# A change to a kernel

A Trainium2 kernel in raw Bass. Each change is traced through the code before it is run; then its result is given, and at the end why.

## The inputs

From the reference program:

~~~python
D_MODEL = 1024
BATCH = 1
SEQ = 256
DEPTH = 2
GRID_W = 64
CTX_LEN = 256
EPS = 1e-6
POOL_WINDOWS = (2, 4, 8, 16)
POOL_GROUPS = 4
POOL_GROUP_DIM = D_MODEL // 16
POOL_WIDTH = POOL_GROUPS * POOL_GROUP_DIM
SGU_CHUNK = 128
SGU_HEADS = 4
SGU_HEAD_DIM = D_MODEL // 16
SGU_WIDTH = SGU_HEADS * SGU_HEAD_DIM
NA_HEAD_DIM = 64
NA_HEADS = D_MODEL // 128
NA_WIDTH = NA_HEADS * NA_HEAD_DIM
NA_KH = 8
NA_KW = 16
ROPE_THETA = 10000.0
N_BRANCH = 3
D_FF = 4 * D_MODEL
P_END = POOL_WIDTH
U_END = P_END + SGU_WIDTH
VS_END = U_END + SGU_WIDTH
Q_END = VS_END + NA_WIDTH
K_END = Q_END + NA_WIDTH
V_END = K_END + NA_WIDTH
PROJ_COLS = V_END + N_BRANCH * D_MODEL
SPLIT_POINTS = (P_END, U_END, VS_END, Q_END, K_END, V_END)
N_MIXERS = 3
D_FF_2 = 4 * D_MODEL
NORM_EPS = 1e-6
ROPE_BASE = 10000.0
A_HEADS = 8
A_DQK = D_MODEL // (2 * A_HEADS)
A_DV = D_MODEL // A_HEADS
A_CHUNK = 128
A_IN = 2 * A_HEADS * A_DQK + A_HEADS * A_DV + D_MODEL + 4 * A_HEADS
SWA_HEADS = 16
def setup_inputs(seed=0):
    out = dict(first_inputs(seed))
    for name, value in second_inputs(seed + 1).items():
        if name != "x":
            out[name + "_2"] = value
    return out
def setup_inputs(seed=0):
    import zlib
    import numpy as np
    out = dict(_drawn_inputs(seed))
    spreads = {}
    factors = {'na_rpb': 7.042,
     'norm_mix_2': 6.592,
     'norm_ffn_2': 4.599,
     'mlstm_head_norm_2': 8.0,
     'swa_sink_2': 8.0,
     'final_norm_2': 2.797}
    for name, (base, spread) in spreads.items():
        noise = np.random.default_rng([zlib.crc32(name.encode()), seed]).standard_normal(out[name].shape)
        drawn = base * np.exp(spread * noise) if base else spread * noise
        out[name] = jnp.asarray(drawn.astype(out[name].dtype))
    for name, factor in factors.items():
        out[name] = (out[name] * factor).astype(out[name].dtype)
    return out
~~~

## The kernel

This version passes the check below. Parts that the changes do not touch are left out, as marked.

~~~python
from contextlib import ExitStack
import numpy as np
import concourse.bass as bass
from concourse import mybir
F32 = mybir.dt.float32
F32R = mybir.dt.float32r
ALU = mybir.AluOpType
ACT = mybir.ActivationFunctionType
AX_X = mybir.AxisListType.X
P = 128
D = 1024
KC = D // P
LAT = 256
CTX = 256
ALL = LAT + CTX
# ... lines 16 to 19 left out
HD = 64
QSCALE = HD ** -0.5
RPB_H, RPB_W = 15, 31
LN_EXP = "natural_log_exp_and_others"
# ... lines 24 to 29 stand in the diff
V_COND = 0
V_BMOD = V_COND + 2 * KC * 2
V_N1 = V_BMOD + 4 * 48
# ... lines 33 to 36 left out
V_GB = V_HN + MH
# ... lines 38 to 43 left out
def make_plan():
    phases = []
    hunits = []
    bank_of, nth = [], []
# ... lines 48 to 57 left out
    def phase(kind, tiles=(), units=0, mods=(), per=1, twice=(), at=None, splits=0, extra=None, banks=(0, 1, 2, 3), halves=(), spread=False, **kw):
        ph = dict(kind=kind, norm=n["norm"], head=n["head"], x=n["x"], s=n["s"], u=n["u"], mu=n["mu"], **kw)
        mods = list(mods)
        steps, rest = [], None
        for i, e in enumerate(tiles):
            st = dict(i=i, s=n["s"] if e is not None else None, u=n["u"], units=e or 0, mods=[], modu=None, modkey=None, parts=[], late=False,
                      half=i in halves, extra=(extra or {}).get(i, ()))
            n["s"] += e is not None
            add_units((e or 0) + len(st["extra"]), banks)
            if at is None or i in at:
                count = 2 if i in twice else per
                st["mods"], mods = mods[:count], mods[count:]
            st["parts"] = [(key, range(2 if spread else 4)) for key in st["mods"]]
            if rest is not None:
                st["parts"].append((rest, range(2, 4)))
            rest = st["mods"][-1] if spread and st["mods"] else None
            full = [key for key, ks in st["parts"] if key[2] and ks[-1] == 3]
            assert len(full) < 2 or kind == "mod0"
            if full:
                st["modu"], st["modkey"] = n["mu"], full[0]
                n["mu"] += 1
            steps.append(st)
        assert not mods and rest is None
        add_units(units, banks)
        n["x"] += splits
        ph.update(steps=steps, end=n["u"])
        if kind == "to_h":
# ... lines 85 to 90 stand in the diff
            n["sq"] += ph["squares"] != "first"
            n["sq7"] += ph["squares"] != "first"
        phases.append(ph)
        return ph
    def blocks(layer, first, last):
        return [(layer, b, half) for b in range(first, last) for half in range(2)]
# ... lines 97 to 101 left out
    for layer in range(4):
        block, l = layer // 2, layer % 2
        cols = ALL if l == 0 else LAT
        nt = cols // P
        base = dict(layer=layer, block=block, l=l, cols=cols)
# ... lines 107 to 109 left out
        n["norm"] += 1
        if block == 0:
            phase("b1_in", tiles=(nt, 2, nt, 2, 2, 2, 2, 4, 4), extra=small,
                  mods=blocks(0, 4, 8) if l == 0 else (), at=range(1, 9), **base)
            if layer == 1:
                phase("load_ctx", block=1)
# ... lines 116 to 125 stand in the diff
            phase("to_h", tiles=(2,) * 4, src="m", gate=2, name="m_out", **base)
        else:
            turns = lambda *cs: tuple(("rope", c) for c in cs)
            phase("s_in", tiles=(2, 2, 2, 4, 2), extra={2: turns(0, 1), 3: turns(8, 9), 4: turns(2, 3)}, **base)
            phase("s_heads", tiles=(2,), extra={0: turns(4, 5, 6, 7)}, banks=(0,), **base)
            n["head"] += 8
            k = n["turn"] % 4
# ... lines 133 to 150 stand in the diff
def build(nc, io):
    plan, bank_of, nth = make_plan()
    ctx = ExitStack()
    with ctx:
        def sb(name, shape, dtype=F32):
            return ctx.enter_context(nc.sbuf_tensor(name, shape, dtype))
        def sem(name):
            return ctx.enter_context(nc.semaphore(name))
        ring = sb("ring", [P, SLOTS, TILE])
        w_h = sb("w_h", [P, 2, TILE], F32R)
        w_l = sb("w_l", [P, 2, TILE], F32R)
        h = sb("h", [P, KC, ALL])
        with nc.sbuf_tensor("hid", [P, 32, 512], F32) as hid:
# ... lines 164 to 170 stand in the diff
        windows = sb("windows", [P, MH, RPB_WIN])
        with nc.sbuf_tensor("x0_h", [P, 4, 512], F32R) as x0_h, nc.sbuf_tensor("x0_l", [P, 4, 512], F32R) as x0_l:
            pass
        mask_r = x0_l[:, 3, :].rearrange("p (q n) -> p q n", q=2)
        ident_r = x0_l[:, 2, LAT:LAT + P]
        work = sb("work", [P, 6, 1024])
        scr = work[:, 1:3, :].rearrange("p b (q n) -> p b q n", q=2)
        pt = work[:, 0:4:3, :].rearrange("p b (q k n) -> p b q k n", q=2, k=4)
        aux = sb("aux", [P, A_SIZE])
        ident = sb("ident", [P, P])
        unit = sb("unit", [P, 5])
        final_w = sb("final_w", [P, KC])
        mean_d = unit[:, 1:2].broadcast_to([P, P])
# ... lines 184 to 186 left out
        mod = sb("mod", [P, 2, 48, 2])
        gain = sb("gain", [P, 2, 2, KC, 2])
# ... lines 189 to 206 left out
        PS = ctx.enter_context(nc.psum_tensor("PS", [P, 8, 512], F32))
# ... lines 208 to 213 left out
        gate = big[:, 12:16, :]
# ... lines 215 to 239 left out
        ssum = pt[:, 0, 0, :, :].rearrange("p b n -> p (b n)")
        nrm = scr[:, 1, :, :]
        weighted = (sqb[:, 0, 0:LAT], sqb[:, 1, 0:LAT], nrm[:, 1, 0:LAT])
        rs = pt[:, 1, 0, :, :].rearrange("p b n -> p (b n)")
# ... lines 244 to 249 left out
        s_mcol = sem("mod_columns_ready")
# ... lines 251 to 265 left out
        s_unit = sem("unit_done")
        s_free = [sem(f"bank_evacuated_{i}") for i in range(4)]
        s_silu = sem("silu_ready")
        s_silu_a = sem("silu_sigmoid")
        s_sq = sem("square_sum_ready")
        s_sqm = sem("mean_square_done")
        s_rstd = sem("inverse_deviation_ready")
        s_sq7 = sem("last_square_ready")
# ... lines 274 to 278 left out
        s_fsum = sem("final_squares_summed")
        s_fmean = sem("final_mean_square_done")
# ... lines 281 to 286 stand in the diff
        s_ff = sem("hidden_ready")
        s_bias = sem("bias_ready")
# ... lines 289 to 336 left out
        def view8(t):
            return t.rearrange("p (k n) -> p k n", k=8)
# ... lines 339 to 350 left out
        for ph in plan:
# ... lines 352 to 407 left out
        tiles, split_raw, mod_raw = [], {}, {}
# ... lines 409 to 420 left out
                    what, count = "mod", 1 + sum(x[0] == "mod" for x in tiles)
# ... lines 422 to 433 left out
        for ph in plan:
# ... lines 435 to 447 left out
        for ph in plan:
# ... lines 449 to 472 left out
        for ph in plan:
# ... lines 474 to 487 left out
        def wait_units(eng, n):
            for b in range(4):
                done = bank_of[:n].count(b)
                if done > 0:
                    eng.wait_ge(s_free[b], done)
        def wait_unit(eng, u):
            eng.wait_ge(s_free[bank_of[u]], nth[u] + 1)
        def norm_item(ph, j):
            parts = segs(ph["width"])
# ... lines 497 to 502 stand in the diff
            return sq_[:, c, :] if c < 8 else sk[:, c - 8, 0:LAT]
        def unit_parts(ph, i):
# ... lines 505 to 507 left out
            return pair, slice(c0 + P * qt, c0 + P * qt + P), slice(c0, ALL), tiles
# ... lines 509 to 533 left out
        mod_unit_of = {st["modkey"][:2]: st["modu"] for ph in plan for st in ph["steps"] if st["modkey"]}
        summed = {}
        for ph in plan:
# ... lines 537 to 540 left out
        before = None
        for ph in plan:
# ... lines 543 to 644 left out
        def _(pe):
            pe.wait_ge(s_vec, 48)
            def tile(st):
                pe.wait_ge(s_wl, 2 * st["s"] + 1)
                return w_h[:, st["s"] % 2, :], w_l[:, st["s"] % 2, :]
            def second_half(st):
                pe.wait_ge(s_wl, 2 * st["s"] + 2)
            def bank(u):
                if nth[u] > 0:
                    pe.wait_ge(s_free[bank_of[u]], nth[u])
                return PS[:, bank_of[u], :]
            def product(out, stat, mov, start, stop):
                kw = dict(skip_group_check=True)
                nc.tensor.matmul(out, stat[0], mov[0], start=start, stop=False, **kw)
                nc.tensor.matmul(out, stat[0], mov[1], start=False, stop=False, **kw)
                return nc.tensor.matmul(out, stat[1], mov[0], start=False, stop=stop, **kw)
# ... lines 661 to 670 left out
            def tokm(st, u, w, tt):
# ... lines 672 to 677 left out
                mm.then_inc(s_unit, 1)
            def both_parts(form, st, w, j, k):
                n = form.get("n", 256)
                if form["stays"]:
                    stat = [form.get("view", view8)(x)[:, k, P * j:P * j + P] for x in w]
                    mov = [x[:, k, 0:n] for x in (a_h, a_l)]
                    return (stat[0], mov[0]), (stat[1], mov[0]), (stat[0], mov[1])
                stat = [x[:, k, P * j:P * j + P] for x in (a_h, a_l)]
                mov = [view8(x)[:, k, :] for x in w]
                return (stat[0], mov[0]), (stat[0], mov[1]), (stat[1], mov[0])
            def first_tiles(need, *tiles):
                ws = [tile(st) for st, _ in tiles]
                outs = [[bank(st["u"] + j)[:, 0:form.get("n", 256)] for j in range(st["units"])] for st, form in tiles]
                def chunk(i, k):
                    st, form = tiles[i]
                    kw = dict(skip_group_check=True)
                    pe.wait_ge(s_xh, need + k + 1)
                    if k == KC // 2:
                        second_half(st)
                    for j in range(st["units"]):
                        a, b, _ = both_parts(form, st, ws[i], j, k)
                        nc.tensor.matmul(outs[i][j], a[0], a[1], start=(k == 0), stop=False, **kw)
                        nc.tensor.matmul(outs[i][j], b[0], b[1], start=False, stop=False, **kw)
                    pe.wait_ge(s_xl, need + k + 1)
                    for j in range(st["units"]):
                        c = both_parts(form, st, ws[i], j, k)[2]
                        mm = nc.tensor.matmul(outs[i][j], c[0], c[1], start=False, stop=(k == KC - 1), **kw)
                        if k == KC - 1:
                            mm.then_inc(s_unit, 1)
                joint = range(KC // 2) if len(tiles) == 2 else ()
                for k in joint:
                    for i in range(2):
                        chunk(i, k)
                for i, (st, _) in enumerate(tiles):
# ... lines 712 to 717 stand in the diff
            def row_products(st):
                for key in st["mods"]:
                    w, b, half = view4(raw_slot(pe, mod_raw[key])), key[1], key[2]
# ... lines 721 to 732 left out
            def first_squares():
# ... lines 734 to 737 left out
                mm.then_inc(s_sqm, 1)
            def mod_unit(st, columns=None):
                if st["modu"] is None or by_dots(st["modkey"]):
                    return
                key = st["modkey"]
                pe.wait_ge(s_mtile, mod_count[key])
                if st["modu"]:
                    pe.wait_ge(s_mcol, columns or st["modu"])
                for s in range(mod_vectors(st["modkey"])):
                    for c in range(4):
                        mm = nc.tensor.transpose(PS[:, 6 + s, P * c:P * c + P], acc_of(key)[:, s, P * c:P * c + P], ident[:, :])
                mm.then_inc(s_mcsum, 1)
# ... lines 750 to 759 left out
                tiles = s_in["steps"] if c not in (6, 7) else ph["steps"]
# ... lines 761 to 765 left out
            def small_unit(ph, u, what, i):
# ... lines 767 to 780 left out
                elif what == "wp":
                    wait_unit(pe, ph["steps"][4]["u"] + 2 + i)
                    wp = aux[:, A_WP + P * i:A_WP + P * i + P]
                    nc.tensor.matmul(bank(u)[:, 0:cols], wp, pooled[:, i, 0:cols],
                                     start=True, stop=True).then_inc(s_unit, 1)
                else:
# ... lines 787 to 801 left out
                    mm.then_inc(s_unit, 1)
            for ph in plan:
                kind, u = ph["kind"], ph["u"]
                cols = ph.get("cols")
                if kind == "mod0":
# ... lines 807 to 814 left out
                    mod_unit(b3, columns=1)
                    nc.tensor.transpose(PS[0:32, 5, 0:P], silu[:, :, :, :].rearrange("p b k v -> p (b k v)"), ident[:, :]
                                        ).then_inc(s_srow, 1)
# ... lines 818 to 824 stand in the diff
                            pe.wait_ge(s_sqctx, 1)
                            nc.tensor.matmul(PS[:, 5, 0:CTX], mean_d, ssum[:, LAT:ALL], start=True, stop=True
                                             ).then_inc(s_sqmc, 1)
                            w = LAT
                        pe.wait_ge(s_sq, ph["sq"] + 1)
                        nc.tensor.matmul(PS[:, 4, 0:w], mean_d, ssum[:, 0:w], start=True, stop=False)
                        pe.wait_ge(s_sq7, ph["sq7"] + 1)
                        nc.tensor.matmul(PS[:, 4, 0:w], mean_d, nrm[:, 0, 0:w], start=False, stop=True
                                         ).then_inc(s_sqm, 1)
# ... lines 834 to 838 left out
                elif kind == "b1_in":
                    steps = ph["steps"]
                    tok, chans = dict(stays=False), dict(stays=True, n=cols)
# ... lines 842 to 845 left out
                    for i, st in list(enumerate(steps))[1 + ph["l"]:]:
# ... lines 847 to 849 left out
                        for j in range(st["units"]):
                            if i in (2, 7, 8):
                                tokm(st, u + j, w, j)
                            else:
                                fm(st, u + j, w, slice(P * j, P * j + P), from_a, ALL if i >= 5 else cols)
# ... lines 855 to 857 left out
                        for e, (what, j) in enumerate(st["extra"]):
                            small_unit(ph, u + st["units"] + e, what, j)
# ... lines 860 to 867 stand in the diff
                            fm(st, st["u"] + c, w, slice(P * c, P * c + P), from_a, cols)
                        mod_unit(st)
                elif kind in ("mix", "post"):
# ... lines 871 to 1196 left out
        def _(act):
            act.wait_ge(s_vec, 48)
            steps = [0]
            def step(ins):
                steps[0] += 1
                ins.then_inc(s_act, 1)
                act.wait_ge(s_act, steps[0])
# ... lines 1204 to 1210 left out
            def round_w(n):
                if n >= NSPLIT or n < rounded[0]:
                    return
                rounded[0] = n + 1
                raw = raw_slot(act, split_raw[n])
                if n >= 2:
                    act.wait_ge(*release[n - 2])
                for c in split_cols(n):
                    nc.scalar.activation(w_h[:, n % 2, c], raw[:, c], ACT.Copy).then_inc(s_wh, 1)
            def round_half(n, i):
                rounded[0] = n + i
                raw = raw_slot(act, split_raw[n])
                act.wait_ge(*release[n - 2])
                c = split_cols(n)[i]
                nc.scalar.activation(w_h[:, n % 2, c], raw[:, c], ACT.Copy).then_inc(s_wh, 1)
# ... lines 1226 to 1230 left out
            def round_hidden(ph, g):
# ... lines 1232 to 1237 left out
                nc.scalar.activation(hidden_pair(g)[0][:, :, 0:cols],
                                     hid[:, 4 * (g % 8):4 * (g % 8) + 4, 0:cols], ACT.Copy).then_inc(s_xh, 1)
            def rounded_norm(ph, j):
                k, parts = norm_item(ph, j)
                act.wait_ge(s_nrm, ph["nrm"] + j + 1)
                for s, c in parts:
# ... lines 1244 to 1249 stand in the diff
            for b in range(2):
                c0 = V_COND + b * 2 * KC
# ... lines 1252 to 1254 left out
            for ph in plan:
                kind, u = ph["kind"], ph["u"]
                cols = ph.get("cols")
                if kind == "mod0":
                    def copy_rows(i):
                        act.wait_ge(s_mtpe, 2 * i + 2)
                        nc.scalar.activation(mod_rows[:, i, :], PS[0:2, i, :], ACT.Copy).then_inc(s_mrow, 1)
# ... lines 1262 to 1264 left out
                    act.wait_ge(s_sqm, 1)
                    inverse_root(rs[:, 0:ALL], PS[:, 4, 0:ALL]).then_inc(s_rstd, 1)
# ... lines 1267 to 1269 left out
                elif kind == "norm":
                    n0 = ph["norm"]
                    w = ph["width"]
                    first = ph["squares"] == "first"
# ... lines 1274 to 1281 left out
                    if ph["squares"] == "joined":
                        act.wait_ge(s_sqmc, 1)
                        inverse_root(rs[:, LAT:ALL], PS[:, 5, 0:CTX]).then_inc(s_rctx, 1)
                        act.wait_ge(s_sqm, n0 + 1)
                        inverse_root(rs[:, 0:LAT], PS[:, 4, 0:LAT], unit[:, 4:5]).then_inc(s_rstd, 1)
                    elif not first:
                        act.wait_ge(s_sqm, n0 + 1)
                        inverse_root(rs[:, 0:w], PS[:, 4, 0:w]).then_inc(s_rstd, 1)
                    which, b = ph["which"], ph["block"]
                    if not ph["final"]:
                        act.wait_ge(s_mcol, mod_unit_of[ph["layer"], 6 * which + 3] + 1)
                    for k in range(0 if ph["final"] else KC):
# ... lines 1294 to 1299 stand in the diff
                        if ph["l"] == 0 and i == 3:
                            act.wait_ge(s_srow, 1)
                            step(nc.scalar.activation(silu_rows, PS[0:32, 5, 0:P], ACT.Copy))
# ... lines 1303 to 1312 left out
                        for j in range(st["units"]):
# ... lines 1314 to 1319 left out
                            elif i in (3, 4):
                                act.wait_ge(s_unit, u + j + 1)
                                nc.scalar.activation(
                                    qT[:, 2 * (i - 3) + j, 0:cols].rearrange("p (q n) -> p q n", n=P)[:, :, ::-1],
                                    PS[:, bank_of[u + j], 0:cols].rearrange("p (q n) -> p q n", n=P), ACT.Copy,
                                    scale=QSCALE).then_inc(s_free[bank_of[u + j]], 1)
                            elif i >= 7:
                                copy_unit(u + j, v_tm[:, j, 256 * (i - 7):256 * (i - 7) + 256], slice(0, 256))
# ... lines 1328 to 1333 stand in the diff
                elif kind == "to_h" and ph["src"] == "ff":
# ... lines 1335 to 1342 stand in the diff
                    nc.scalar.preload_act_table_set(EXP_TANH)
                    def exps(i):
# ... lines 1345 to 1349 left out
                        for a in range(2):
                            ins = nc.scalar.activation(scr[:, 0, a, 0:nk], PS[:, 4 + a, 0:nk], ACT.Exp,
                                                       bias=nmax[:, x % 2, a:a + 1],
# ... lines 1353 to 1397 left out
                elif kind == "post":
                    def round_y(c):
# ... lines 1400 to 1403 left out
                        nc.scalar.activation((m_h if c < 4 else a_h)[:, c, 0:cols], yT[:, c, 0:cols], ACT.Copy,
                                             scale=0.5).then_inc(s_xh, 1)
# ... lines 1406 to 1415 left out
                elif kind == "m_in":
                    for i, st, u in steps_of(ph):
# ... lines 1418 to 1433 left out
                        if i == 0:
                            act.wait_ge(s_unit, u + 1)
                            for j in range(4):
                                ins = nc.scalar.activation(G[:, j, :], PS[32 * j:32 * j + MH, bank_of[u], :], ACT.Identity,
                                                           bias=vec[32 * j:32 * j + MH, V_GB:V_GB + 1])
                            ins.then_inc(s_free[bank_of[u]], 1)
                            wait_unit(act, u)
                        for j in range(st["units"] if 1 <= i < 5 else 0):
                            copy_unit(u + j, (mq if i < 3 else mk)[:, 2 * ((i - 1) % 2) + j, :], slice(0, 512),
                                      scale=1.0 if i < 3 else QSCALE)
# ... lines 1444 to 1561 left out
        def _(dve):
            dve.wait_ge(s_vec, 48)
            steps = [0]
            def step(ins):
                steps[0] += 1
                ins.then_inc(s_dve, 1)
                dve.wait_ge(s_dve, steps[0])
# ... lines 1569 to 1573 left out
            def split_w(n):
                if n >= NSPLIT or n < split[0]:
                    return
                split[0] = n + 1
                for i, c in enumerate(split_cols(n)):
                    dve.wait_ge(s_wh, 2 * n + i + 1)
                    if n >= 2:
                        dve.wait_ge(*release[n - 2])
                    V.tensor_tensor(w_l[:, n % 2, c], ring[:, slot_of[split_raw[n]], c],
                                    w_h[:, n % 2, c].bitcast(F32), ALU.subtract).then_inc(s_wl, 1)
            def split_half(n, i):
                split[0] = n + i
                c = split_cols(n)[i]
                dve.wait_ge(s_wh, 2 * n + i + 1)
                V.tensor_tensor(w_l[:, n % 2, c], ring[:, slot_of[split_raw[n]], c],
                                w_h[:, n % 2, c].bitcast(F32), ALU.subtract).then_inc(s_wl, 1)
# ... lines 1590 to 1644 left out
            def mod_columns(st):
# ... lines 1646 to 1667 left out
                if b in (3, 9):
                    which = 0 if b == 3 else 1
# ... lines 1670 to 1699 left out
            def rotate(ph, u, c):
# ... lines 1701 to 1707 left out
                dve.wait_ge(s_unit, u + 1)
                V.tensor_tensor(tmp, tiles_of(PS[:, bank_of[u], 0:LAT]), sin, ALU.mult)
                step(V.tensor_tensor(x, x, cos, ALU.mult))
                V.tensor_tensor(x, x, tmp, ALU.add).then_inc(s_free[bank_of[u]], 1)
                wait_unit(dve, u)
            def sine_part(u, r):
                dve.wait_ge(s_unit, u + 1)
                if r >= 2:
                    dve.wait_ge(s_rot, r - 1)
                V.tensor_tensor(turned[:, r % 2, :], PS[:, bank_of[u], 0:LAT], aux[:, A_ROPE + LAT:A_ROPE + 2 * LAT],
                                ALU.mult).then_inc(s_free[bank_of[u]], 1)
# ... lines 1719 to 1737 left out
            def rest_norm(ph, j):
                k, parts = norm_item(ph, j)
                dve.wait_ge(s_xh, ph["x"] + j + 1)
                for s, c in parts:
                    ins = V.scalar_tensor_tensor(
                        out=a_l[:, k, c], in0=nrm[:, j % 2, c],
# ... lines 1744 to 1749 stand in the diff
                    scaled(ph, KC + j + 1)
                    rest_norm(ph, KC + j)
                    rest_norm(ph, KC + j + 1)
            def normed_gate_input(ph):
# ... lines 1754 to 1758 left out
                sq = pt[:, 0, :, :, :].rearrange("p a b n -> p (a b n)").rearrange("p (t n) -> p t n", t=4)[:, 0:nt, :]
# ... lines 1760 to 1766 left out
                V.tensor_tensor(x, x, inv.unsqueeze(2).broadcast_to([P, nt, 256]), ALU.mult).then_inc(s_sgu, 1)
            def small_unit(ph, u, what, c):
# ... lines 1769 to 1772 left out
                elif what == "wp":
                    dve.wait_ge(s_unit, u + 1)
# ... lines 1775 to 1777 left out
                    V.scalar_tensor_tensor(out=m_l[:, c, 0:cols], in0=src, scalar=vec[:, v:v + 1],
                                           in1=hi.bitcast(F32), op0=ALU.mult, op1=ALU.subtract
                                           ).then_inc(s_free[bank_of[u]], 1)
                else:
                    dve.wait_ge(s_unit, u + 1)
# ... lines 1783 to 1793 left out
            for ph in plan:
# ... lines 1795 to 1800 left out
                    mod_tile(b3["mods"][0], b3, [None, None])
                    mod_columns(b1)
                    mod_tile(b3["mods"][1], b3, [None, None])
# ... lines 1804 to 1809 left out
                elif kind == "norm":
                    n0, w = ph["norm"], ph["width"]
                    first = ph["squares"] == "first"
                    if not ph["final"] and not first:
                        split_w(ph["s"] + 1)
                    if ph["squares"] == "joined":
                        dve.wait_ge(s_mcol, mod_unit_of[2, 3] + 1)
                        step(V.tensor_tensor(gain[:, 0, 0, :, 0], gain[:, 0, 0, :, 0], vec[:, V_FIN:V_FIN + KC], ALU.mult))
                        dve.wait_ge(s_rctx, 1)
                    dve.wait_ge(s_rstd, n0 + 1)
                    if not ph["final"]:
                        dve.wait_ge(s_mcol, mod_unit_of[ph["layer"], 6 * ph["which"] + 3] + 1)
                    if ph["final"]:
# ... lines 1823 to 1827 left out
                        V.scalar_tensor_tensor(out=h[:, KC - 1, 0:LAT], in0=h[:, KC - 1, 0:LAT], scalar=last_gain,
                                               in1=rs[:, 0:LAT], op0=ALU.mult, op1=ALU.mult).then_inc(s_fin, 1)
# ... lines 1830 to 1832 left out
                    for k in range(KC):
                        rest_norm(ph, k)
                        if k + 2 < KC:
                            scaled(ph, k + 2)
                        if first and k == 0:
# ... lines 1838 to 1843 stand in the diff
                            context_norm(plan[plan.index(ph) - 1], CTX_CHUNKS[i])
                        if ph["l"] == 1 and i == 2:
# ... lines 1846 to 1855 left out
                elif kind == "mix":
                    n = len(ph["heads"])
                    tiles, per = ph["steps"], n // 4
                    s0, lat0 = ph["s"], n - 8
                    def rowmax(i):
# ... lines 1861 to 1864 left out
                        if nk == ALL:
                            dve.wait_ge(s_bias, nbias(ph, i - lat0) + 1)
                            add = bias[:, :, LAT * (i % 2):LAT * (i % 2) + LAT]
# ... lines 1868 to 1932 left out
                elif kind == "post":
# ... lines 1934 to 1941 left out
                    for i, st, u in steps_of(ph):
# ... lines 1943 to 1945 left out
                        for j in range(4 if i >= 3 else 0):
                            c = 4 * (i - 3) + j
                            wait_unit(dve, gate_unit(c))
                            dve.wait_ge(s_unit, u + j + 1)
                            gt, y = gate_a[:, c, 0:cols], yT[:, c, 0:cols]
                            V.scalar_tensor_tensor(out=gt, in0=gt, scalar=1.0, in1=PS[:, bank_of[u + j], 0:cols],
                                                   op0=ALU.add, op1=ALU.mult).then_inc(s_free[bank_of[u + j]], 1)
                            if c >= 4:
                                wait_unit(dve, u + j)
                                dve.wait_ge(s_ys, KC * ph["l"] + c + 1)
                                V.tensor_tensor(y, y, gt, ALU.add).then_inc(s_y47, 1)
# ... lines 1957 to 1959 left out
                elif kind == "to_h":
                    dve.wait_ge(s_mcol, mod_unit_of[ph["layer"], 2 * ph["gate"] + 1] + 1)
                    if ph["src"] == "m":
                        dve.wait_ge(s_hfin, KC)
                    if ph["src"] == "ff" and ph["layer"] == 1:
# ... lines 1965 to 1973 stand in the diff
                            for s, cc in segs(cols):
                                ins = V.scalar_tensor_tensor(
                                    out=h[:, c, cc], in0=PS[:, bank_of[u + j], cc],
                                    scalar=mod[:, ph["layer"] % 2, 8 * ph["gate"] + c, s:s + 1],
                                    in1=h[:, c, cc], op0=ALU.mult, op1=ALU.add)
                            ins.then_inc(s_free[bank_of[u + j]], 1)
                            if ph["src"] == "ff" and ph["layer"] == 1:
                                wait_unit(dve, u + j)
# ... lines 1982 to 1993 stand in the diff
                elif kind == "m_in":
                    def scan_rows(d):
# ... lines 1996 to 2173 left out
                def step(ins):
                    steps[0] += 1
                    ins.then_inc(s_pool, 1)
                    pool.wait_ge(s_pool, steps[0])
# ... lines 2178 to 2320 left out
    for base in (0, HD):
# ... lines 2322 to 2358 left out
    for cc, cx in (("c", "c_ctx"), ("c_2", "c_ctx_2")):
# ... lines 2360 to 2401 left out
~~~

## The check

Each version is built for the chip and then run in the instruction-level simulator with its race detector on. The run must end, and the outputs must be finite and agree with the reference within bounds. A version can fail by a data race, a semaphore race, a deadlock, NaN or inf, wrong values, a read of memory that it has not written, or a refusal by the build. The simulator fills memory that was never written with NaN and refuses most reads of bytes that still belong to an earlier tile.

## Change 1, to the kernel above

~~~diff
--- before.py
+++ after.py
@@ -24,6 +24,8 @@
 EXP_TANH = "exp_and_others"
 RPB_WIN = 5 * RPB_W + GRID
 SLOTS = 4
+RAW_FIRST = (0, 1, 2, 3)
+URAW = ALL + 2
 TILE = 2048
 MH = 8
 MDV = D // MH
@@ -85,6 +87,7 @@
             hunits[:] = [st["u"] + c for st in steps for c in range(st["units"])]
         if kind == "norm":
             ph["hunits"] = list(hunits)
+            ph["raw"] = False
             ph["squares"] = {0: "first", 4: "joined"}.get(n["norm"], "layer")
             ph["sq"], ph["sq7"], ph["nrm"] = n["sq"], n["sq7"], n["nrm"]
             n["nrm"] += KC * ph["passes"]
@@ -116,10 +119,9 @@
             heads = ([("ctx", h) for h in range(8)] if l == 0 else []) + [("lat", h) for h in range(8)]
             phase("mix", tiles=(2, 2, 4) * 4 + (2,), halves=(2, 5, 8, 11), banks=(0, 1, 2), heads=heads, **base)
             n["head"] += len(heads)
-            phase("post", tiles=(2, 2, 2, 4, 4), splits=KC, mods=blocks(0, 8, 9) if l == 0 else (),
+            phase("post", tiles=(2, 2, 2, 4, 4), splits=KC, mods=blocks(0, 8, 10) if l == 0 else (),
                   heads=heads, **base)
-            phase("to_h", tiles=(2,) * 4, src="y", gate=2, name="w_o",
-                  mods=blocks(0, 9, 10) if l == 0 else (), **base)
+            phase("to_h", tiles=(2,) * 4, src="y", gate=2, name="w_o", **base)
         elif l == 0:
             phase("m_in", tiles=(1,) + (2,) * 4 + (4,), halves=(0,), mods=blocks(2, 9, 10), at=(3, 4), **base)
             phase("m_heads", tiles=(2, 4, 2, 4, 2, 4, 2), banks=(0, 1, 2), splits=KC, **base)
@@ -133,18 +135,20 @@
             phase("to_h", tiles=(2,) * 4, src="attn", gate=2, name="s_out",
                   banks=tuple((2, 3, 0, 1)[(j - k) % 4] for j in range(4)), **base)
         phase("norm", final=False, which=1, width=cols, passes=1, splits=KC, **base)
+        phases[-1]["raw"] = layer in RAW_FIRST
         n["norm"] += 1
         spread = layer == 1
         in_ff1, at1, in_ff2, at2 = {
-            0: (blocks(0, 10, 12) + blocks(1, 0, 8), range(16), blocks(1, 8, 12) + blocks(2, 2, 5) + blocks(2, 0, 2), range(16)),
-            1: (blocks(2, 5, 7) + [(2, 7, 0)], range(1, 15, 3), [(2, 7, 1)] + blocks(2, 8, 9), range(0, 9, 4)),
-            2: (blocks(2, 10, 12) + blocks(3, 0, 6), range(16), blocks(3, 6, 12), range(12)),
+            0: (blocks(0, 10, 12) + blocks(1, 0, 8), range(2, 16), blocks(1, 8, 12) + blocks(2, 2, 5) + blocks(2, 0, 2), range(16)),
+            1: (blocks(2, 5, 7) + [(2, 7, 0)], range(2, 15, 3), [(2, 7, 1)] + blocks(2, 8, 9), range(0, 9, 4)),
+            2: (blocks(2, 10, 12) + blocks(3, 0, 6), range(2, 16), blocks(3, 6, 12), range(12)),
             3: ((), (), (), ())}[layer]
-        phase("ff1", tiles=(2,) * 16, mods=in_ff1, at=at1, twice=(3, 7, 11, 15) if layer == 0 else (), spread=spread, **base)
+        phase("ff1", tiles=(2,) * 16, mods=in_ff1, at=at1, twice={0: (3, 5, 7, 9, 11, 13), 2: (5, 11)}.get(layer, ()), spread=spread, **base)
         phase("to_h", tiles=((0,) * 7 + (4,)) * 2, splits=16, mods=in_ff2, at=at2, twice=(2, 6) if layer == 0 else (), spread=spread, src="ff", gate=5, name="ff2", **base)
         if layer == 0:
             phases[-1]["steps"][-1]["late"] = True
         if layer == 3:
+            assert all(ph["raw"] for ph in phases if ph["kind"] == "norm" and ph["which"] == 1 and ph["layer"] in RAW_FIRST)
             phase("norm", final=True, which=2, width=LAT, passes=1, **base)
             n["norm"] += 1
     return phases, bank_of, nth
@@ -164,7 +168,11 @@
             pass
         m_h = sb("m_h", [P, KC, 512], F32R)
         m_l = sb("m_l", [P, KC, 512], F32R)
+        with nc.sbuf_tensor("raw_h", [P, KC, URAW], F32R) as raw_h, nc.sbuf_tensor("raw_l", [P, KC, URAW], F32R) as raw_l:
+            pass
         big = sb("big", [P, 16, 512])
+        sb("raw_tail", [P, 32])
+        shifted = sb("shifted", [P, 4, 2])
         a_h = sb("a_h", [P, KC, 512], F32R)
         a_l = sb("a_l", [P, KC, 512], F32R)
         bias = sb("bias", [P, 2, 512])
@@ -281,6 +289,9 @@
         s_frs = sem("final_inverse_deviation_ready")
         s_hfin = sem("latents_final_normed")
         s_nrm = sem("normed_ready")
+        s_rawh = sem("unnormed_rounded")
+        s_rawl = sem("unnormed_split")
+        s_scaledu = sem("unit_scaled_by_deviation")
         s_dve = sem("dve_step")
         s_act = sem("act_step")
         s_pool = sem("pool_step")
@@ -497,6 +508,14 @@
             return j % KC, (parts if ph["passes"] == 1 else parts[j // KC:j // KC + 1])
         def segs(width):
             return [(0, slice(0, LAT))] + ([(1, slice(LAT, ALL))] if width == ALL else [])
+        def raw_count(ph):
+            return (KC + 1) * sum(layer in RAW_FIRST for layer in range(ph["layer"]))
+        def raw_units(ph):
+            return 4 * sum(layer < ph["layer"] for layer in RAW_FIRST)
+        def raw_cols(s):
+            return slice(0, LAT) if s == 0 else slice(LAT + 2, ALL + 2)
+        def norm_after(ph):
+            return plan[plan.index(ph) + 1]
         def rope_chunk(ph, c):
             if ph["block"] == 0:
                 return (qT if c < 4 else kT)[:, c % 4, 0:LAT]
@@ -712,6 +731,29 @@
                     for k in range(len(joint), KC):
                         chunk(i, k)
                     mod_unit(st)
+            def raw_tiles(ph, tiles):
+                n0, norm = raw_count(ph), plan[plan.index(ph) - 1]
+                w, wide = norm["width"], norm["width"] == ALL
+                for i, st in enumerate(tiles):
+                    ws = tile(st)
+                    outs = [bank(st["u"] + c)[:, 0:LAT + 2] for c in range(2)]
+                    for k in range(KC):
+                        if k == KC // 2:
+                            second_half(st)
+                        pe.wait_ge(s_rawl, n0 + k + 2)
+                        for c in range(2):
+                            stat = [view8(x)[:, k, P * c:P * c + P] for x in ws]
+                            mm = product(outs[c], stat, [x[:, k, 0:LAT + 2] for x in (raw_h, raw_l)], k == 0, k == KC - 1)
+                            if wide:
+                                mm = product(PS[:, 5 + i, LAT * c:LAT * c + LAT], stat,
+                                             [x[:, k, LAT + 2:ALL + 2] for x in (raw_h, raw_l)], k == 0, k == KC - 1)
+                            if k == KC - 1:
+                                mm.then_inc(s_unit, 1)
+                        if i == 0 and k == (1 if wide else 2):
+                            pe.wait_ge(s_sq7, norm["sq7"] + 1)
+                            nc.tensor.matmul(PS[:, 4, 0:w], mean_d, nrm[:, 0, 0:w], start=True, stop=True
+                                             ).then_inc(s_sqm, 1)
+                    mod_unit(st)
             def stay_awake(n, spare_bank=7):
                 for _ in range(n):
                     nc.tensor.transpose(PS[:, spare_bank, 0:P], ident[:, :], ident[:, :])
@@ -818,7 +860,7 @@
                     pe.wait_ge(s_const, CONST)
                 elif kind == "norm":
                     w = ph["width"]
-                    if ph["squares"] == "first":
+                    if ph["squares"] == "first" or ph["raw"]:
                         pass
                     else:
                         if ph["squares"] == "joined":
@@ -860,8 +902,13 @@
                         mod_unit(st)
                 elif kind == "ff1":
                     steps, chans = ph["steps"], dict(stays=True, n=cols)
-                    together = 2 if ph["l"] == 1 else 1
-                    first_tiles(ph["x"] - KC, *((st, chans) for st in steps[:together]))
+                    together = 2 if ph["l"] == 1 or ph["layer"] in RAW_FIRST else 1
+                    if ph["layer"] in RAW_FIRST:
+                        raw_tiles(ph, steps[:together])
+                        first_tiles(ph["x"] - KC, (steps[together], chans))
+                        together += 1
+                    else:
+                        first_tiles(ph["x"] - KC, *((st, chans) for st in steps[:together]))
                     for st in steps[together:]:
                         w = tile(st)
                         for c in range(2):
@@ -1244,6 +1291,26 @@
                     ins = nc.scalar.activation(a_h[:, k, c], nrm[:, j % 2, c], ACT.Identity,
                                                bias=mod[:, ph["layer"] % 2, 24 * ph["which"] + k, s:s + 1])
                 ins.then_inc(s_xh, 1)
+            def round_raw(ph, c):
+                if c == 0:
+                    act.wait_ge(s_mcol, mod_unit_of[ph["layer"], 9] + 1)
+                wait_unit(act, ph["steps"][c // 2]["u"] + c % 2)
+                if c == 0:
+                    shift = mod[:, ph["layer"] % 2, 24:24 + KC, 0:1 + (ph["l"] == 0)]
+                    if ph["l"]:
+                        shift = shift.broadcast_to([P, KC, 2])
+                    nc.scalar.activation(raw_h[:, :, LAT:LAT + 2], shift, ACT.Copy).then_inc(s_rawh, 1)
+                for s, cc in segs(ph["cols"]):
+                    ins = nc.scalar.activation(raw_h[:, c, raw_cols(s)], h[:, c, cc], ACT.Copy,
+                                               scale=gain[:, ph["layer"] % 2, 1, c, s:s + 1])
+                ins.then_inc(s_rawh, 1)
+            def shifted_relu(ph, i):
+                act.wait_ge(s_scaledu, raw_units(ph) + i + 1)
+                u = ph["steps"][i // 2]["u"] + i % 2
+                for s, cc in segs(ph["cols"]):
+                    x = hid[:, i, cc]
+                    ins = nc.scalar.activation(x, x, ACT.Relu, bias=shifted[:, i, s:s + 1])
+                ins.then_inc(s_free[bank_of[u]], 1)
             def load_rows(hh):
                 nc.scalar.dma_start(decay_rows[hh % 2], rows_dram[hh, :, :].partition_broadcast(P)
                                     ).then_inc(s_rows[hh % 2], 16)
@@ -1294,6 +1361,13 @@
                         rounded_norm(ph, k)
                         if first and k == 5:
                             round_w(1)
+                        if ph["raw"]:
+                            if ph["l"] == 1 and k == 1:
+                                round_w(ph["s"] + 2)
+                                shifted_relu(norm_after(ph), 0)
+                                shifted_relu(norm_after(ph), 1)
+                            elif ph["l"] == 0 and k in (4, 5):
+                                round_half(ph["s"] + 2, k - 4)
                 elif kind == "b1_in":
                     nt = cols // P
                     for i, st, u in steps_of(ph):
@@ -1328,6 +1402,10 @@
                 elif kind == "ff1":
                     for i, st, u in steps_of(ph):
                         for c in range(2):
+                            if ph["layer"] in RAW_FIRST and i < 2:
+                                if i or ph["l"] == 0:
+                                    shifted_relu(ph, 2 * i + c)
+                                continue
                             copy_unit(u + c, hid[:, 2 * i + c, 0:cols], slice(0, cols), ACT.Relu)
                         if i == 12:
                             round_hidden(ph, 0)
@@ -1335,8 +1413,12 @@
                     for i, st, u in steps_of(ph):
                         round_hidden(ph, i + 1)
                 elif kind == "to_h":
+                    raw = ph["layer"] in RAW_FIRST
                     for i, st, u in steps_of(ph):
-                        pass
+                        for c in range(2 * i - 2, 2 * i) if raw and i else ():
+                            round_raw(ph, c)
+                    for c in (6, 7) if raw else ():
+                        round_raw(ph, c)
                 elif kind == "mix":
                     n = len(ph["heads"])
                     tiles, per, y0 = ph["steps"], n // 4, KC * ph["l"]
@@ -1744,6 +1826,29 @@
                         scalar=mod[:, ph["layer"] % 2, 24 * ph["which"] + k, s:s + 1],
                         in1=a_h[:, k, c].bitcast(F32), op0=ALU.add, op1=ALU.subtract)
                 ins.then_inc(s_xl, 1)
+            def rest_raw(ph, c):
+                n0 = raw_count(ph)
+                if c == 0:
+                    dve.wait_ge(s_rawh, n0 + 1)
+                    shift = mod[:, ph["layer"] % 2, 24:24 + KC, 0:1 + (ph["l"] == 0)]
+                    if ph["l"]:
+                        shift = shift.broadcast_to([P, KC, 2])
+                    V.tensor_tensor(raw_l[:, :, LAT:LAT + 2], shift, raw_h[:, :, LAT:LAT + 2].bitcast(F32), ALU.subtract
+                                    ).then_inc(s_rawl, 1)
+                dve.wait_ge(s_rawh, n0 + c + 2)
+                for s, cc in segs(ph["cols"]):
+                    ins = V.scalar_tensor_tensor(out=raw_l[:, c, raw_cols(s)], in0=h[:, c, cc],
+                                                 scalar=gain[:, ph["layer"] % 2, 1, c, s:s + 1],
+                                                 in1=raw_h[:, c, raw_cols(s)].bitcast(F32), op0=ALU.mult, op1=ALU.subtract)
+                ins.then_inc(s_rawl, 1)
+            def scale_unit(ph, i):
+                u = ph["steps"][i // 2]["u"] + i % 2
+                dve.wait_ge(s_unit, u + 1)
+                V.tensor_copy(shifted[:, i, :], PS[:, bank_of[u], LAT:LAT + 2])
+                for s, cc in segs(ph["cols"]):
+                    src = PS[:, bank_of[u], 0:LAT] if s == 0 else PS[:, 5 + i // 2, LAT * (i % 2):LAT * (i % 2) + LAT]
+                    ins = V.tensor_tensor(hid[:, i, cc], src, rs[:, cc], ALU.mult)
+                ins.then_inc(s_scaledu, 1)
             def context_norm(ph, chunks):
                 for j in chunks[::2]:
                     scaled(ph, KC + j)
@@ -1838,6 +1943,18 @@
                             split_half(0, 1)
                         elif first and k == 5:
                             split_w(1)
+                        if ph["raw"]:
+                            if ph["l"] == 1 and k == 1:
+                                scale_unit(norm_after(ph), 0)
+                                scale_unit(norm_after(ph), 1)
+                                split_w(ph["s"] + 2)
+                            elif k == KC - 1:
+                                if ph["l"] == 0:
+                                    for i in range(2):
+                                        scale_unit(norm_after(ph), i)
+                                        split_half(ph["s"] + 2, i)
+                                scale_unit(norm_after(ph), 2)
+                                scale_unit(norm_after(ph), 3)
                 elif kind == "b1_in":
                     for i, st, u in steps_of(ph):
                         if ph["l"] == 1 and i in CTX_CHUNKS:
@@ -1965,9 +2082,12 @@
                         fin = vec[:, V_FIN:V_FIN + KC]
                         step(V.tensor_tensor(final_w[:, :], fin, fin, ALU.mult))
                         step(V.tensor_scalar(final_w[:, :], final_w[:, :], EPS, None, ALU.add))
+                    raw = ph["src"] != "ff" and ph["layer"] in RAW_FIRST
                     for i, st, u in steps_of(ph):
                         if ph["src"] == "ff" and i + 1 < 16:
                             rest_hidden(ph, i + 1)
+                        for c in range(2 * i - 2, 2 * i) if raw and i else ():
+                            rest_raw(ph, c)
                         for j in range(st["units"]):
                             c = (2 * i + j) if ph["src"] != "ff" else 4 * (i // 8) + j
                             dve.wait_ge(s_unit, u + j + 1)
@@ -1982,12 +2102,19 @@
                                 weighted_square(c)
                             elif c == KC - 1:
                                 wait_unit(dve, u + j)
-                                V.tensor_tensor(nrm[:, 0, 0:cols], h[:, c, 0:cols], h[:, c, 0:cols], ALU.mult
-                                                ).then_inc(s_sq7, 1)
+                                square = nrm[:, 0, 0:cols]
+                                ins = V.tensor_tensor(square, h[:, c, 0:cols], h[:, c, 0:cols], ALU.mult)
+                                if raw:
+                                    step(ins)
+                                    dve.wait_ge(s_sq, norm_after(ph)["sq"] + 1)
+                                    ins = V.tensor_tensor(square, square, ssum[:, 0:cols], ALU.add)
+                                ins.then_inc(s_sq7, 1)
                             if st["late"]:
                                 key = st["parts"][-1][0]
                                 last = [None, None] if j == 0 else last
                                 mod_tile(key, st, last, range(j, j + 1))
+                    for c in (6, 7) if raw else ():
+                        rest_raw(ph, c)
                 elif kind == "ff1":
                     for _ in steps_of(ph):
                         pass
~~~

### Trace

1. Hunks in order.
   - Constants `RAW_FIRST` and `URAW` (514), and a `raw` flag on norms.
   - Mod blocks (0,9) move from `to_h` to `post`. The ff1 `at` sets change for layers 0 to 2, and the `twice` sets for layers 0 and 2.
   - `raw_h` and `raw_l` overlay the `big` region; `raw_tail` and `shifted` are added.
   - Three semaphores are added: `s_rawh`, `s_rawl`, `s_scaledu`. Counting helpers come with them.
   - PE gets `raw_tiles`, using unit banks, banks 5 and 6, and bank 4 for the mean. The raw norm no longer does its own mean matmuls. ff1 runs two raw tiles, then `first_tiles` on step 2.
   - ACT gets `round_raw` and `shifted_relu`, with calls in norm, ff1 and `to_h`.
   - DVE gets `rest_raw` and `scale_unit`. The last square is summed with `ssum` on DVE, and split calls are placed in norm.

2. Do the mod lists fit the asserts?
   - Layer 0 ff1: 4 + 16 = 20 keys; `range(2, 16)` is 14 steps, plus six twice, gives 20.
   - Layer 1: 4 + 1 = 5 keys on steps 2, 5, 8, 11, 14, and the spread remainder lands on 15.
   - Layer 2: 4 + 12 = 16 keys; 14 + 2 = 16.
   - Layer 0 post: 4 keys over 5 steps.
   - Two consecutive keys hold only one second half, so `len(full) < 2` holds.

3. Is the overlay large enough?
   - `raw_h` is 8·514·4 = 16448 bytes, so the pair is 32896. `big` is 32768 and `raw_tail` is 128, total 32896: an exact fit.
   - Inside `hid` the overlay starts after `m_h` and `m_l`, at chunk 16. `scale_unit` writes chunks 0 to 3, in the `m_h` area. Chunks 16 and up belong to step 8 and later, after PE has left the raw tiles.
   - Earlier users of `big` lie largely in left-out lines, so nothing is claimed about them.

4. Do the raw counts match?
   - For c=0 the shift gives one increment of `s_rawh` and one of `s_rawl`. Each of eight chunks gives one more, so 9 per layer, equal to `(KC + 1)`.
   - PE at k=0 waits n0+2 (shift and chunk 0), at k=4 n0+6, at k=7 n0+9. All are reachable.
   - `s_scaledu` gains 4 per layer, and `raw_units` is 4 times the earlier layers.
   - Columns 256 and 257 of both raw buffers are written by the shift operations before PE reads `0:LAT + 2`. The context lives at 258:514.

5. Can the mean matmul deadlock?
   - DVE order in `to_h` step 3 is `rest_raw(4)`, `rest_raw(5)`, units 6 and 7, the square, `s_sq7`, then `rest_raw(6)` and `rest_raw(7)`. PE waits for `s_sq7` after k=1 (wide) or k=2, and needs chunks 6 and 7 only later.
   - DVE steps the square, waits for `s_sq`, then adds `ssum`. The single matmul with start and stop gives the same mean. PE's read of `nrm[:, 0]` precedes `s_sqm`, then `s_rstd`, then DVE's rewrite. No cycle is seen.

6. Do tile s+2 and the bank frees close?
   - With l=0, ACT at k=4 and 5 waits `release[s]`, met once step 0's units finish. PE step 0 needs nothing from ACT's norm. DVE at k=7 runs `scale_unit(0)`, `split_half(…,0)`, `scale_unit(1)`, `split_half(…,1)`, then units 2 and 3.
   - `split_half` has no release wait of its own, but its `s_wh` wait follows ACT's release wait.
   - With l=1, ACT's relus at k=1 follow DVE's scale at k=1, whose `s_xh` need is already met. The order closes.

7. Do two units share a bank safely in time?
   - For wide norms, unit 2's context goes to bank 6 columns 0:256 and unit 3's to 256:512. `scale_unit(2)` waits only `s_unit >= u + 1` for unit 2. PE then still has c=1, k=7 to issue, three matmuls of which write bank 6.
   - Between units 0 and 1 the same concern closes. DVE at k=7 has waited for `s_xh` from ACT, issued after ACT's `release[s]` waits.
   - For units 2 and 3 no printed wait covers PE's tail, so a bank 6 overlap is possible. Before it reads bank 6, DVE first does a two-column copy and the latent multiply, so an actual meeting depends on timing.

8. Do the accumulation flags survive that sharing?
   - The call is `product(PS[:, 5 + i, LAT * c:LAT * c + LAT], …, k == 0, k == KC - 1)`, inside `for c in range(2)`, inside the k loop.
   - k=0, c=0: the first matmul has start=True on bank 5 columns 0:256. The next two add, so the columns hold chunk 0.
   - k=0, c=1: start=True on bank 5 columns 256:512. The Trainium skill's PSUM page states that such a matmul clears the written bits of the whole 2 KiB bank in the quadrants written, not only of its own columns. Data in 0:256 stays, but its bits are now clear.
   - k=1, c=0: start=False meets clear bits in 0:256, so it overwrites. Chunk 0's product is lost. Later matmuls add chunks 1 to 7.
   - k=7, c=0 ends with seven chunks out of eight. Columns 256:512 keep all eight, since c=0 never starts again.
   - Bank 6 at i=1 repeats this. The unit banks hold one group each, so latents are unharmed.

9. Does the loss reach an output?
   - `wide` is true for layers 0 and 2. `scale_unit(0)` and `scale_unit(2)` copy the short sums to `hid[:, 0, LAT:ALL]` and `hid[:, 2, LAT:ALL]`, and ff2 uses them.
   - Two of 32 hidden chunks lack an eighth of their terms for every context token. The context `h` feeds the next layer, whose attention reads context keys and values. Nothing adds the missing chunk back. The numbers stay finite, because the overwritten columns hold real products.

10. Weighing. Counts, overlay size and wait order close where printed. The bank 6 read beside PE's last writes is possible, depending on timing. The cleared written bits in banks 5 and 6 are certain on every schedule and raise no error of their own. The forecast is finite but wrong values, with the bank conflict as the lesser alternative.

Verdict before the run: it gives wrong values (chance of passing: 5 in 100).

### Result

The version failed with a data race.

~~~text
PsumBankConflict: PSUM bank conflict (core 0): DVE READ(PS) and the earlier PE WRITE(PS) both use PSUM bank 6, partitions 0-31, and nothing orders them: the earlier instruction is PE instruction #2144 and engine DVE is only synchronized with PE instructions through #2138.
Prior Instruction I-3298 :  PE Matmult out=[dt.float32@PS_set+3328:[[4096, 128], [1, 256]]] in=[dt.float32r@raw_h_set+3856:[[4112, 128], [1, 256]], dt.float32r@w_l_set+1920:[[4096, 128], [1, 128]]] start_tensor_calc=False stop_tensor_calc=True tile_size=(128, 128) tile_position=(0, 0)  update:S[unit_done]++1
Current Instruction I-18686 : DVE TensorTensor out=[dt.float32@hid_set+1280:[[16384, 128], [1, 256]]] in=[dt.float32@PS_set+3072:[[4096, 128], [1, 256]], dt.float32@work_set+3328:[[6144, 128], [1, 256]]] op=AluOpType.mult  update:S[unit_scaled_by_deviation]++1
~~~

## Trying a fix

Step 7 found it: PE #2144, unit 3's last bank 6 write, meets `scale_unit(2)`'s read, synchronized only through #2138. The repair must wait for both units of the pair. Step 8's flag fault, which the run did not reach, needs one `start` per shared context bank.

~~~diff
--- before.py
+++ after.py
@@ -747,5 +747,5 @@
                             if wide:
                                 mm = product(PS[:, 5 + i, LAT * c:LAT * c + LAT], stat,
-                                             [x[:, k, LAT + 2:ALL + 2] for x in (raw_h, raw_l)], k == 0, k == KC - 1)
+                                             [x[:, k, LAT + 2:ALL + 2] for x in (raw_h, raw_l)], k == 0 and c == 0, k == KC - 1)
                             if k == KC - 1:
                                 mm.then_inc(s_unit, 1)
@@ -1844,5 +1844,5 @@
             def scale_unit(ph, i):
                 u = ph["steps"][i // 2]["u"] + i % 2
-                dve.wait_ge(s_unit, u + 1)
+                dve.wait_ge(s_unit, u + 2 - i % 2)
                 V.tensor_copy(shifted[:, i, :], PS[:, bank_of[u], LAT:LAT + 2])
                 for s, cc in segs(ph["cols"]):
~~~

`u + 2 - i % 2` is the step's base plus two for either unit, so PE has left bank 5 or 6 before DVE reads it. PE's second unit needs nothing from `scale_unit`, so no deadlock follows. The c=0 start clears the bank's bits; c=1 then overwrites at k=0 and adds afterwards. No counts change. The remaining risk is an overlay hazard with users of `big` in left-out lines, in a later layer. Chance of passing: 84 in 100.

The patched version passed the check.

The pass confirms that no reported race remains and that the outputs agree; the patched version was not run on a chip. Neither hunk was tested alone. The wait cures the race; at `l == 1`, where no context bank is shared, it orders more than needed. The try's "which the run did not reach" is false of the flagged matmuls, already issued at k=0; unreached was the output comparison.

## Why change 1 failed

The deciding rule is the checker's, printed in its message: two engines on one bank and the same partitions need an order between them, even on disjoint columns. Before the change each unit of `first_tiles` had its own bank, `bank(st["u"] + j)[:, 0:form.get("n", 256)]`, latents and context together, so a wait for that unit's increment covered all of it.

The second fault's rule is in the Trainium skill's PSUM page: a start clears the written bits of the whole bank in the quadrants written, and a later matmul without a start overwrites where the bit is clear.

The same page says that a TensorE write with a VectorE read on one bank and quadrant raises `PSUM_COLLISION`, disjoint columns included, and spoils reads. On a chip the read could return wrong data whenever the two accesses overlap in time; that overlap was not run.

The trace in hindsight. Step 7 found the exact pair and said rightly that PE still has c=1 of k=7 to issue, with three matmuls that write bank 6. Its close, "an actual meeting depends on timing", holds for a chip. The error is in step 10, which took that timing into the forecast and ranked the pair below the accumulation loss. That treats the check as if the accesses had to coincide. The check names a race detector, and the message tests whether something "orders them"; `dve.wait_ge(s_unit, u + 1)` orders nothing after c=0. That makes the conflict certain for the checker, while wrong values show only when a finished run is compared.

Step 8's fault stands by the PSUM page, but no run shows the values it would give.

To carry over. When two units' accumulations are packed into one PSUM bank, check that every other engine's read of either half is ordered against every matmul that writes either half in the same quadrants. Here the k loop alternates between the halves, so a read of a finished half must wait for the last matmul of both. Check too that, while both groups are open, only the first matmul issued in that bank and quadrant has a start. Rank a missing order as a certain race for the checker, ahead of a value fault that shows only at the final comparison.
